# A change to a kernel

A Trainium2 kernel in Tile. Each change is traced through the code before it is run; then its result is given, and at the end why.

## The inputs

From the reference program:

~~~python
D_MODEL = 1024
BATCH = 1
SEQ = 512
DEPTH = 1
N_META = 16
ATTN_HEADS = 4
ATTN_DK = 64
ATTN_DV = 2 * ATTN_DK
ATTN_WIDTH = ATTN_HEADS * ATTN_DV
CONV_WIDTH = D_MODEL - ATTN_WIDTH
CONV_K = 3
MIX_WIDTH = ATTN_WIDTH + CONV_WIDTH
Q_COLS = ATTN_HEADS * 2 * ATTN_DK
K_COLS = Q_COLS
V_COLS = ATTN_WIDTH
IN_COLS = Q_COLS + K_COLS + V_COLS + 3 * CONV_WIDTH
Q_BLOCK = 128
REL_BUCKETS = 32
REL_MAX_DIST = 128
PEER_HEADS = 8
PEER_NKEYS = 128
PEER_N = PEER_NKEYS * PEER_NKEYS
PEER_DQ = 256
PEER_TOPK = 16
PEER_CHUNK = 256
DEEPNORM_ALPHA = (2 * DEPTH) ** 0.25
DEEPNORM_BETA = (8 * DEPTH) ** -0.25
LN_EPS = 1e-5
RMS_EPS = 1e-5
NEG_BIG = -1e30
kernel_name = "hymba_diffattn_shortconv_peer_deepnorm"
_first_inputs = setup_inputs
_narrow_inputs = setup_inputs
~~~

The reference program's inputs, by name, type and shape:

~~~text
x: float32 [1, 512, 1024]
meta_tokens: float32 [16, 1024]
ln_in_g: float32 [1024]
ln_in_b: float32 [1024]
rel_bias: float32 [32, 4]
w_in: float32 [1, 1024, 3072]
conv_w: float32 [1, 3, 512]
lambda_q1: float32 [1, 64]
lambda_k1: float32 [1, 64]
lambda_q2: float32 [1, 64]
lambda_k2: float32 [1, 64]
subln_g: float32 [1, 128]
w_out: float32 [1, 1024, 1024]
ln1_g: float32 [1, 1024]
ln1_b: float32 [1, 1024]
peer_w_q: float32 [1, 1024, 2048]
peer_sub_keys: float32 [1, 8, 2, 128, 128]
peer_u: float32 [1, 16384, 1024]
peer_v: float32 [1, 16384, 1024]
ln2_g: float32 [1, 1024]
ln2_b: float32 [1, 1024]
~~~

## The kernel

This version passes the check below. Parts that the changes do not touch are left out, as marked.

~~~python
import math
from contextlib import ExitStack
import numpy as np
import concourse.bass as bass
import concourse.tile as tile
from concourse import mybir
F32 = mybir.dt.float32
F16 = mybir.dt.float16
I32 = mybir.dt.int32
U32 = mybir.dt.uint32
AF = mybir.ActivationFunctionType
OP = mybir.AluOpType
AX = mybir.AxisListType
P = 128
D = 1024
KT = D // P
NM = 16
T = 512
NT = T // P
L = NM + T
H = 4
DK = 64
PH = 8
NK = 128
K = 16
ALPHA = 2.0 ** 0.25
EPS = 1e-5
NEG = -1e30
LAM0 = 0.8 - 0.6 * math.exp(0.0)
WS = 256.0
GS = 64.0
RW = 655
NB = 32
DT = 3
TD = DT * P
CT = 32
TB = 8
LAG = 3
LATE = 4
GG = 4
NSP = 36
NR = 20
SIDE = 3.1
def _bcast(ap, n):
    return bass.AP(tensor=ap.tensor, offset=ap.offset, ap=[[0, P], [1, n]])
def build(tc, A, out):
    nc = tc.nc
    V, S, G, PE, SY = nc.vector, nc.scalar, nc.gpsimd, nc.tensor, nc.sync
    PSUM, DRAM = bass.MemoryType.PSUM, bass.MemoryType.DRAM
    st = ExitStack()
    per = st.enter_context(tc.tile_pool(name="per", bufs=1))
    small = st.enter_context(tc.tile_pool(name="small", bufs=4))
    dram = st.enter_context(tc.tile_pool(name="dram", bufs=1, space=DRAM))
    psA = st.enter_context(tc.tile_pool(name="psA", bufs=2, space=PSUM))
    ps_ = st.enter_context(ExitStack())
    psB = ps_.enter_context(tc.tile_pool(name="psB", bufs=6, space=PSUM))
    def bank(dt=F32):
        return psB.tile([P, 512 if dt == F32 else 1024], dt, name="b" if dt == F32 else "bh", tag="b")
    def bankA():
        return psA.tile([P, 512], F32, name="pa")
    x1 = [per.tile([P, D], F32, name=f"x1_{i}") for i in range(NT)]
    tTh = per.tile([P, KT, L], F16, name="tTh")
    tTl = per.tile([P, KT, L], F16, name="tTl")
    ident = per.tile([P, P], F16, name="ident")
    mhalf = per.tile([P, 1], F32, name="mhalf")
    V.memset(mhalf, -0.5)
    def rstd(var, n, eps):
        ve = small.tile([P, 1], F32, name="ve")
        y = small.tile([P, 1], F32, name="ry")
        t = small.tile([P, 1], F32, name="rt")
        V.tensor_scalar(ve[:n], var, eps, None, op0=OP.add)
        G.tensor_tensor(y[:n], ve[:n], mhalf[:n], op=OP.pow)
        V.scalar_tensor_tensor(t[:n], y[:n], y[:n], ve[:n], op0=OP.mult, op1=OP.mult)
        V.tensor_scalar(t[:n], t[:n], -0.5, 1.5, op0=OP.mult, op1=OP.add)
        V.tensor_tensor(y[:n], y[:n], t[:n], op=OP.mult)
        return y
    def layer_norm(x, n, g, b, pool_add, act_norm=False, halves=None):
        stt = small.tile([P, 2, 6], F32, name="bst")
        mv = small.tile([P, 2], F32, name="bmv")
        for c in range(2):
            V.bn_stats(stt[:n, c, :], x[:n, c * 512:(c + 1) * 512])
        V.bn_aggr(mv[:n], stt[:n])
        r = rstd(mv[:n, 1:2], n, EPS)
        if halves:
            for c in range(2):
                cs = slice(c * 512, c * 512 + 512)
                y = x[:n, cs]
                V.tensor_scalar(y, y, mv[:n, 0:1], r[:n], op0=OP.subtract, op1=OP.mult)
                V.tensor_tensor(y, y, g[:n, cs], op=OP.mult)
                V.tensor_tensor(y, y, b[:n, cs], op=OP.add)
                halves(cs)
            return
        if act_norm:
            mr = small.tile([P, 1], F32, name="mr")
            V.scalar_tensor_tensor(mr[:n], mv[:n, 0:1], -1.0, r[:n], op0=OP.mult, op1=OP.mult)
            S.activation(x[:n], x[:n], AF.Identity, bias=mr[:n], scale=r[:n])
        else:
            V.tensor_scalar(x[:n], x[:n], mv[:n, 0:1], r[:n], op0=OP.subtract, op1=OP.mult)
        V.tensor_tensor(x[:n], x[:n], g[:n], op=OP.mult)
        (G if pool_add else V).tensor_tensor(x[:n], x[:n], b[:n], op=OP.add)
    def split(hi, lo, src, scale):
        S.activation(hi, src, AF.Copy, scale=scale)
        V.scalar_tensor_tensor(lo, src, scale, hi, op0=OP.mult, op1=OP.subtract)
    def split_pool(hi, lo, src, scale):
        S.activation(src, src, AF.Copy, scale=scale)
        S.activation(hi, src, AF.Copy)
        G.tensor_tensor(lo, src, hi, op=OP.subtract)
    rw = ExitStack()
    wst = rw.enter_context(tc.tile_pool(name="wst", bufs=3, side="right"))
    def split_rows(x, n, pool, lo_eng):
        xh = pool.tile([P, D], F16, name="xh")
        xl = pool.tile([P, D], F16, name="xl")
        S.activation(xh[:n], x[:n], AF.Copy)
        lo_eng.tensor_tensor(xl[:n], x[:n], xh[:n], op=OP.subtract)
        return xh, xl
    def rows_to_T(xs, n, c0, dve=False):
        for s, d in zip(xs, (tTh, tTl)):
            p = bank(F16).rearrange("p (k t) -> p k t", k=KT)
            for k in range(KT):
                PE.transpose(p[:, k, :n], s[:n, k * P:(k + 1) * P], ident[:n, :n])
            (S.copy if d is tTh and not dve else V.tensor_copy)(d[:, :, c0:c0 + n], p[:, :, :n])
    def load_w(src, nb, pool=False):
        wh = wst.tile([P, KT, 512], F16, name="wh")
        wl = wst.tile([P, KT, 512], F16, name="wl")
        for j in range(4):
            w = wst.tile([P, 2, 512], F32, name="w", bufs=4)
            s = slice(j * 2, j * 2 + 2)
            SY.dma_start(w, src[nb, :, s, :])
            (split_pool if pool else split)(wh[:, s, :], wl[:, s, :], w, WS)
        return wh, wl
    def mm3(o, lh, ll, rh, rl, nk, first=True, last=True):
        n = 0
        for k in range(nk):
            for a, b in ((lh, rh), (lh, rl), (ll, rh)):
                m = PE.matmul(o, a(k), b(k), start=first and n == 0, stop=last and n == 3 * nk - 1)
                n += 1
        return m
    def top16(o, oi, x, tmp):
        V.max(o[:, 0:8], x)
        V.max_index(oi[:, 0:8], o[:, 0:8], x)
        V.match_replace(out=tmp, in_to_replace=o[:, 0:8], in_values=x, imm_value=-3.0e38)
        V.max(o[:, 8:16], tmp)
        V.max_index(oi[:, 8:16], o[:, 8:16], tmp)
    with ExitStack() as s1:
        q = s1.enter_context(tc.tile_pool(name="q", bufs=1))
        lnv = [q.tile([P, D], F32, name=f"lnv{j}") for j in range(2)]
        xm = q.tile([NM, D], F32, name="xm", tag="gc")
        SY.dma_start(x1[0], A["x"][0:P, :])
        SY.dma_start(lnv[0], _bcast(A["ln_in_g"], D))
        SY.dma_start(lnv[1], _bcast(A["ln_in_b"], D))
        SY.dma_start(ident, A["ident"])
        SY.dma_start(x1[1], A["x"][P:2 * P, :])
        bias = [q.tile([P, L], F32, name=f"bias{h}") for h in range(H)]
        lam = q.tile([P, 1], F32, name="lam")
        ld = q.tile([P, 2], F32, name="ld")
        sg = q.tile([P, P], F32, name="sg")
        cw = q.tile([P, 4, 3], F32, name="cw")
        wk = s1.enter_context(tc.tile_pool(name="wk", bufs=2))
        lv = wk.tile([P, 4, DK], F32, name="lv", tag="y", bufs=1)
        qh = q.tile([P, H, T], F16, name="qh")
        ql = q.tile([P, H, T], F16, name="ql")
        kh = q.tile([P, H, L], F16, name="kh")
        kl = q.tile([P, H, L], F16, name="kl")
        vh = q.tile([P, NT, T], F16, name="vh")
        vl = q.tile([P, NT, T], F16, name="vl")
        vmh = q.tile([NM, T], F16, name="vmh")
        vml = q.tile([NM, T], F16, name="vml")
        mixh = q.tile([P, KT, T], F16, name="mixh")
        mixl = q.tile([P, KT, T], F16, name="mixl")
        gc = q.tile([P, 4, 2 + T], F32, name="gc", tag="gc")
        def projT(w, c, r0, r1):
            p = bank()
            cs = slice(c * P, (c + 1) * P)
            mm3(p[:, :r1 - r0], lambda k: w[0][:, k, cs], lambda k: w[1][:, k, cs],
                lambda k: tTh[:, k, r0:r1], lambda k: tTl[:, k, r0:r1], KT)
            return p[:, :r1 - r0]
        W = {}
        def tile_v(i):
            n = NM if i < 0 else P
            r0 = 0 if i < 0 else NM + i * P
            x = xm if i < 0 else x1[i]
            if i == 0:
                xh = wk.tile([P, D], F16, name="xh")
                xl = wk.tile([P, D], F16, name="xl")
                def half(cs):
                    S.activation(xh[:, cs], x[:, cs], AF.Copy)
                    V.tensor_tensor(xl[:, cs], x[:, cs], xh[:, cs], op=OP.subtract)
                layer_norm(x, n, *lnv, pool_add=False, halves=half)
                rows_to_T((xh, xl), n, r0)
            else:
                layer_norm(x, n, *lnv, pool_add=i > 1, act_norm=i > 0)
                rows_to_T(split_rows(x, n, wk, G if i > 1 else V), n, r0)
            if "v" not in W:
                W["v"] = load_w(A["w_in"], 2)
                SY.dma_start(xm, A["meta_tokens"])
                for k in range(2, NT):
                    SY.dma_start(x1[k], A["x"][k * P:(k + 1) * P, :])
            wv = W["v"]
            p = bank()
            mm3(p[:n], lambda k: tTh[:, k, r0:r0 + n], lambda k: tTl[:, k, r0:r0 + n],
                lambda k: wv[0][:, k, :], lambda k: wv[1][:, k, :], KT)
            if i < 0:
                split(vmh, vml, p[:n], 1.0 / WS)
            else:
                split(vh[:, i, :], vl[:, i, :], p[:n], 1.0 / WS)
        for i in (0, 1, 2, 3, -1):
            tile_v(i)
        wkk = load_w(A["w_in"], 1)
        oh = wk.tile([NB + 1, RW], F32, name="bkt", tag="lg")
        SY.dma_start(oh, A["bucket"])
        rb = wk.tile([NB + 1, H], F32, name="rb", bufs=1)
        V.memset(rb[NB:NB + 1, :], NEG)
        SY.dma_start(rb[:NB, :], A["rel_bias"])
        row = wk.tile([H, RW], F32, name="row", tag="lg")
        for c0, c1 in ((0, 512), (512, RW)):
            p = bank()
            PE.matmul(p[:H, :c1 - c0], rb, oh[:, c0:c1], start=True, stop=True)
            S.copy(row[:, c0:c1], p[:H, :c1 - c0])
        drow = dram.tile([H, RW], F32, name="drow")
        scr = dram.tile([H, P, RW], F32, name="scr")
        S.dma_start(drow, row)
        dr, sk = drow[:, :], scr[:, :, :]
        G.dma_start(scr, bass.AP(tensor=dr.tensor, offset=dr.offset, ap=[[RW, H], [0, P], [1, RW]]))
        for h in range(H):
            G.dma_start(bias[h], bass.AP(tensor=sk.tensor, offset=sk.offset + h * P * RW + 127,
                                         ap=[[RW - 1, P], [1, L]]))
        for j, n in enumerate(("lambda_q1", "lambda_k1", "lambda_q2", "lambda_k2")):
            SY.dma_start(lv[:, j, :], _bcast(A[n], DK))
        SY.dma_start(sg, _bcast(A["subln_g"], P))
        SY.dma_start(cw, A["conv_w"])
        wq_ = load_w(A["w_in"], 0)
        for h in range(H):
            split(kh[:, h, :NM], kl[:, h, :NM], projT(wkk, h, 0, NM), 1.0 / WS)
            split(kh[:, h, NM:], kl[:, h, NM:], projT(wkk, h, NM, L), 1.0 / WS)
        SY.dma_start(lnv[0], _bcast(A["ln1_g"], D))
        SY.dma_start(lnv[1], _bcast(A["ln1_b"], D))
        for i in range(NT):
            S.activation(x1[i], x1[i], AF.Copy, scale=ALPHA)
        for j in range(2):
            V.scalar_tensor_tensor(lv[:, 2 * j, :], lv[:, 2 * j, :], 1.0, lv[:, 2 * j + 1, :],
                                   op0=OP.mult, op1=OP.mult, accum_out=ld[:, j:j + 1])
        S.activation(ld, ld, AF.Exp)
        V.tensor_tensor(lam, ld[:, 0:1], ld[:, 1:2], op=OP.subtract)
        V.tensor_scalar(lam, lam, LAM0, None, op0=OP.add)
        V.tensor_scalar(sg, sg, 1.0 - LAM0, None, op0=OP.mult)
        for h in range(H):
            split(qh[:, h, :], ql[:, h, :], projT(wq_, h, NM, L), 1.0 / WS)
        def conv_gc(c):
            if c == 0:
                W["gc"] = load_w(A["w_in"], 4, pool=True)
            S.activation(gc[:, c, :2], projT(W["gc"], c, NM - 2, NM), AF.Copy, scale=1.0 / WS)
            S.activation(gc[:, c, 2:], projT(W["gc"], c, NM, L), AF.Copy, scale=1.0 / WS)
        def conv_z(c):
            if c == 0:
                W["z"] = load_w(A["w_in"], 5, pool=True)
            for s, r0, r1 in ((slice(0, 2), NM - 2, NM), (slice(2, 2 + T), NM, L)):
                V.scalar_tensor_tensor(gc[:, c, s], projT(W["z"], c, r0, r1), 1.0 / WS, gc[:, c, s],
                                       op0=OP.mult, op1=OP.mult)
        def conv_gb(c):
            if c == 0:
                W["gb"] = load_w(A["w_in"], 3, pool=True)
            y = wk.tile([P, T], F32, name="y", bufs=1)
            V.tensor_scalar(y, gc[:, c, 2:], cw[:, c, 2:3], None, op0=OP.mult)
            V.scalar_tensor_tensor(y, gc[:, c, 1:1 + T], cw[:, c, 1:2], y, op0=OP.mult, op1=OP.add)
            V.scalar_tensor_tensor(y, gc[:, c, :T], cw[:, c, 0:1], y, op0=OP.mult, op1=OP.add)
            V.scalar_tensor_tensor(y, projT(W["gb"], c, NM, L), 1.0 / WS, y, op0=OP.mult, op1=OP.mult)
            S.activation(mixh[:, 4 + c, :], y, AF.Copy)
            V.tensor_tensor(mixl[:, 4 + c, :], y, mixh[:, 4 + c, :], op=OP.subtract)
        def out_proj(i, nb):
            for b in range(2):
                if ("wo", b) not in W:
                    W["wo", b] = load_w(A["w_out"], b, pool=True)
            p = bank()
            w = W["wo", nb]
            ts = slice(i * P, (i + 1) * P)
            mm3(p, lambda k: mixh[:, k, ts], lambda k: mixl[:, k, ts],
                lambda k: w[0][:, k, :], lambda k: w[1][:, k, :], KT)
            c = slice(nb * 512, nb * 512 + 512)
            V.scalar_tensor_tensor(x1[i][:, c], p, 1.0 / WS, x1[i][:, c], op0=OP.mult, op1=OP.add)
            if nb == 1:
                last = i >= 2
                layer_norm(x1[i], P, *lnv, pool_add=not last, act_norm=not last)
                W["x", i] = split_rows(x1[i], P, wk, V if last else G)
        def out_T(i):
            rows_to_T(W["x", i], P, NM + i * P, dve=i == NT - 1)
            if i:
                S.activation(x1[i], x1[i], AF.Copy, scale=ALPHA)
        pp_, pt_, o_ = {}, {}, {}
        def att_a(i, h):
            c0 = 384 - P * i
            w = NM + P * (i + 1)
            lg = wk.tile([P, 2, L], F32, name="lg")
            qs = slice(i * P, (i + 1) * P)
            for m in range(2):
                r = slice(m * DK, (m + 1) * DK)
                for f0 in range(0, w, 512):
                    f1 = min(w, f0 + 512)
                    p = bankA()
                    mm3(p[:, :f1 - f0], lambda k: qh[r, h, qs], lambda k: ql[r, h, qs],
                        lambda k: kh[r, h, f0:f1], lambda k: kl[r, h, f0:f1], 1)
                    V.scalar_tensor_tensor(lg[:, m, f0:f1], p[:, :f1 - f0], DK ** -0.5,
                                           bias[h][:, c0 + f0:c0 + f1], op0=OP.mult, op1=OP.add)
            nm = small.tile([P, 2], F32, name="nm")
            z = small.tile([P, 2], F32, name="z")
            V.tensor_reduce(nm, lg[:, :, :w], axis=AX.X, op=OP.max, negate=True)
            for m in range(2):
                S.activation(lg[:, m, :w], lg[:, m, :w], AF.Exp, bias=nm[:, m:m + 1],
                             accum_out=z[:, m:m + 1])
            ph = wk.tile([P, 2, L], F16, name="ph", bufs=3)
            pl = wk.tile([P, 2, L], F16, name="pl")
            S.activation(ph[:, :, :w], lg[:, :, :w], AF.Copy)
            G.tensor_tensor(pl[:, :, :w], lg[:, :, :w], ph[:, :, :w], op=OP.subtract)
            pp_[i, h] = ph, pl, z
        def att_t(i, h):
            nb = i + 1
            ph, pl, z = pp_.pop((i, h))
            pT = wk.tile([P, 2, 2, NT, P], F16, name="pT")
            pTm = wk.tile([NM, 2, 2, P], F16, name="pTm")
            tm = bank(F16).rearrange("p (a m t) -> p a m t", a=4, m=2)
            for a, s in enumerate((ph, pl)):
                t = bank(F16).rearrange("p (m b t) -> p m b t", m=2, b=4)
                for m in range(2):
                    PE.transpose(tm[:NM, a, m, :], s[:, m, :NM], ident)
                    for b in range(nb):
                        PE.transpose(t[:, m, b, :], s[:, m, NM + b * P:NM + (b + 1) * P], ident)
                (S.copy if a == 0 else V.tensor_copy)(pT[:, a, :, :nb, :], t[:, :, :nb, :])
            S.copy(pTm, tm[:NM, :2])
            pt_[i, h] = pT, pTm, z
        def att_b(i, h):
            nb = i + 1
            pT, pTm, z = pt_.pop((i, h))
            po = bank()
            hs = slice(h * P, (h + 1) * P)
            for m in range(2):
                o = po[:, m * P:(m + 1) * P]
                mm3(o, lambda k: pTm[:, 0, m, :], lambda k: pTm[:, 1, m, :],
                    lambda k: vmh[:, hs], lambda k: vml[:, hs], 1, last=False)
                mm3(o, lambda k: pT[:, 0, m, k, :], lambda k: pT[:, 1, m, k, :],
                    lambda k: vh[:, k, hs], lambda k: vl[:, k, hs], nb, first=False)
            rz = small.tile([P, 2], F32, name="rz")
            V.reciprocal(rz, z)
            V.tensor_tensor(rz[:, 1:2], rz[:, 1:2], lam, op=OP.mult)
            o0 = wk.tile([P, P], F32, name="o0")
            o1 = wk.tile([P, P], F32, name="o1")
            V.tensor_scalar(o1, po[:, P:2 * P], rz[:, 1:2], None, op0=OP.mult)
            V.scalar_tensor_tensor(o0, po[:, :P], rz[:, 0:1], o1, op0=OP.mult, op1=OP.subtract)
            ss = small.tile([P, 1], F32, name="ss")
            V.scalar_tensor_tensor(o1, o0, 1.0 / P, o0, op0=OP.mult, op1=OP.mult, accum_out=ss)
            r = rstd(ss, P, EPS)
            V.scalar_tensor_tensor(o0, o0, r, sg, op0=OP.mult, op1=OP.mult)
            oh_ = wk.tile([P, 2, P], F16, name="ohl")
            S.activation(oh_[:, 0, :], o0, AF.Copy)
            V.tensor_tensor(oh_[:, 1, :], o0, oh_[:, 0, :], op=OP.subtract)
            o_[i, h] = oh_
        def att_c(i, h):
            oh_ = o_.pop((i, h))
            t = bank(F16)
            for a in range(2):
                PE.transpose(t[:, a * P:(a + 1) * P], oh_[:, a, :], ident)
            S.copy(mixh[:, h, i * P:(i + 1) * P], t[:, :P])
            V.tensor_copy(mixl[:, h, i * P:(i + 1) * P], t[:, P:2 * P])
        units = [(i, h) for i in range(NT) for h in range(H)]
        fill = [(f, (c,)) for f in (conv_gc, conv_z, conv_gb) for c in range(4)]
        fill += [(out_proj, (0, 0)), (out_proj, (0, 1)),
                 (out_proj, (1, 0)), (lambda: (out_proj(1, 1), out_T(0)), ())]
        att_a(*units[0])
        att_a(*units[1])
        for n, u in enumerate(units):
            if n + 2 < len(units):
                att_a(*units[n + 2])
            att_t(*u)
            if fill:
                f, args = fill.pop(0)
                f(*args)
            att_b(*u)
            if n:
                att_c(*units[n - 1])
        for i in range(2, NT):
            for nb in range(2):
                if (i, nb) == (NT - 1, 0):
                    att_c(*units[-1])
                out_proj(i, nb)
            out_T(i - 1)
        wqs = {0: load_w(A["w_q"], 0)}
        pq0 = [bank() for _ in range(4)]
        def pq_mm(w, pq, r0, r1):
            for c in range(4):
                cs = slice(c * P, (c + 1) * P)
                mm3(pq[c][:, r0:r1], lambda k: w[0][:, k, cs], lambda k: w[1][:, k, cs],
                    lambda k: tTh[:, k, NM + r0:NM + r1], lambda k: tTl[:, k, NM + r0:NM + r1], KT)
        pq_mm(wqs[0], pq0, 0, 384)
        out_T(NT - 1)
        pq_mm(wqs[0], pq0, 384, 512)
    per2 = st.enter_context(tc.tile_pool(name="per2", bufs=1))
    iot = per2.tile([P, NK], F16, name="iot", tag="g0")
    SY.dma_start(iot, A["iota"])
    svt = per2.tile([P, NT, PH, 2, K], F32, name="svt", tag="g1")
    sv = [svt[:, i] for i in range(NT)]
    iv = [per2.tile([P, PH, 2, K], U32, name=f"iv{i}") for i in range(NT)]
    gscr = dram.tile([P, NK // GG, DT * (P // CT), GG * CT], F32, name="gscr")
    ascr = dram.tile([NK, P, TD], F32, name="ascr")
    i16 = per2.tile([P, K, K], F16, name="i16")
    SY.dma_start(i16, A["iota16"])
    idx = per2.tile([P, P], I32, name="idx")
    gat = per2.tile([P, P], F32, name="gat")
    gact = per2.tile([P, P], F32, name="gact")
    acc = per2.tile([P, D], F32, name="acc")
    up = st.enter_context(tc.tile_pool(name="up", bufs=2))
    actp = st.enter_context(tc.tile_pool(name="actp", bufs=NR))
    lastu = [None]
    apair = [None]
    UHL = {}
    def u_load(n1):
        uf = up.tile([P, KT, NK], F32, name="uf", bufs=5)
        SY.dma_start(uf, A["uT"][n1])
        uh = up.tile([P, KT, NK], F16, name="uh", bufs=3)
        ul = up.tile([P, KT, NK], F16, name="ul", bufs=3)
        split(uh, ul, uf, WS)
        UHL[n1] = uh, ul
    def u_prod(n1):
        if n1 not in UHL:
            u_load(n1)
        uh, ul = UHL.pop(n1)
        p = bankA()
        lastu[0] = mm3(p[:, :TD], lambda k: uh[:, k, :], lambda k: ul[:, k, :],
                       lambda k: tTh[:, k, NM + P:], lambda k: tTl[:, k, NM + P:], KT)
        if n1 % 2 == 0:
            apair[0] = actp.tile([P, 2, TD], F32, name="act", bufs=NR // 2)
        a = apair[0][:, n1 % 2, :]
        S.activation(a, p[:, :TD], AF.Gelu, scale=1.0 / WS)
        return a
    ACT = {}
    def u_first(n1):
        if n1 not in UHL:
            u_load(n1)
        if n1 + 1 < NSP + NR:
            u_load(n1 + 1)
        ACT[n1] = u_prod(n1)
        if n1 < NSP:
            del ACT[n1]
            if n1 % 2:
                G.dma_start(ascr[n1 - 1:n1 + 1].rearrange("n p t -> p n t"), apair[0])
    with ExitStack() as s5:
        kp = s5.enter_context(tc.tile_pool(name="kp", bufs=1, side="right"))
        keyh = kp.tile([P, PH, 2, NK], F16, name="keyh")
        keyl = kp.tile([P, PH, 2, NK], F16, name="keyl")
        for hf in range(4):
            kf = kp.tile([P, 2, 2, NK], F32, name="kf")
            SY.dma_start(kf, A["keysT"][:, 2 * hf:2 * hf + 2])
            split(keyh[:, 2 * hf:2 * hf + 2], keyl[:, 2 * hf:2 * hf + 2], kf, WS)
        for nb in range(4):
            if nb < 3:
                wqs[nb + 1] = load_w(A["w_q"], nb + 1, pool=True)
            w = wqs.pop(nb)
            if nb == 0:
                pq = pq0
            else:
                pq = [bank() for _ in range(4)]
                pq_mm(w, pq, 0, 512)
            todo = []
            for hh in range(2):
                h = nb * 2 + hh
                pqh = kp.tile([P, 2, T], F16, name="pqh", bufs=2)
                pql = kp.tile([P, 2, T], F16, name="pql", bufs=2)
                for j in range(2):
                    split(pqh[:, j, :], pql[:, j, :], pq[2 * hh + j], 1.0 / WS)
                for i in range(NT):
                    ts = slice(i * P, (i + 1) * P)
                    p = bankA()
                    for j in range(2):
                        mm3(p[:, j * NK:(j + 1) * NK], lambda k: pqh[:, j, ts], lambda k: pql[:, j, ts],
                            lambda k: keyh[:, h, j, :], lambda k: keyl[:, h, j, :], 1)
                    sc = kp.tile([P, 2, NK], F32, name="sc", bufs=8)
                    S.activation(sc, p[:, :2 * NK].rearrange("p (j n) -> p j n", j=2), AF.Copy,
                                 scale=1.0 / WS)
                    todo.append((h, i, sc))
            for n, (h, i, sc) in enumerate(todo):
                if nb == 3 and n % 3 == 0:
                    u_first(n // 3)
                s2 = kp.tile([P, 2, NK], F32, name="s2", bufs=2)
# ... lines 481 to 483 left out
    gw = st.enter_context(tc.tile_pool(name="gw", bufs=LAG))
    tk = ExitStack()
    tkp = tk.enter_context(tc.tile_pool(name="tkp", bufs=1, side="right"))
    NC_ = 80
    def finish_topk(i):
        cand = tkp.tile([P, PH, NC_], F32, name="cand")
        c2 = tkp.tile([P, PH, NC_], F32, name="c2", tag="soh")
# ... lines 491 to 496 left out
        sc = tkp.tile([P, PH, K], F32, name="tsc")
        ci = tkp.tile([P, PH, K], U32, name="tci")
# ... lines 499 to 502 left out
        t = [tkp.tile([P, PH, K], U32, name=f"ti{j}") for j in range(2)]
        fs = tkp.tile([P, 4, PH, K], F32, name="tf", tag="cand")
        f = [fs[:, j] for j in range(4)]
        V.tensor_scalar(t[0], ci, 3, None, op0=OP.logical_shift_right)
        V.tensor_scalar(t[1], ci, 7, None, op0=OP.bitwise_and)
        V.tensor_copy(f[0], t[0])
        V.tensor_copy(f[1], t[1])
        V.scalar_tensor_tensor(f[2], f[0], 9.0, f[1], op0=OP.is_equal, op1=OP.mult)
        V.tensor_tensor(f[1], f[1], f[2], op=OP.subtract)
        V.tensor_scalar(f[3], f[0], 1.0, 8.0, op0=OP.is_equal, op1=OP.mult)
        ab = tkp.tile([P, 2, PH, K], F16, name="ab")
# ... lines 514 to 516 left out
        ivh = tkp.tile([P, PH, 2, K], F16, name="ivh")
        V.tensor_copy(ivh, iv[i])
        yield 2.0
        sel = [tkp.tile([P, PH, K], F16, name=f"sel{j}") for j in range(2)]
        for j in range(2):
            o = tkp.tile([P, PH, K, K], F16, name="soh", tag="soh")
# ... lines 523 to 530 left out
        d = tkp.tile([P, PH, K], F32, name="td")
        V.tensor_tensor(d, sc, sc[:, :, 0:1].to_broadcast([P, PH, K]), op=OP.subtract)
        S.activation(d, d, AF.Exp)
        z = tkp.tile([P, PH], F32, name="tz")
        V.tensor_reduce(z, d, axis=AX.X, op=OP.add)
        V.reciprocal(z, z)
        V.tensor_tensor(d, d, z.unsqueeze(2).to_broadcast([P, PH, K]), op=OP.mult)
# ... lines 538 to 544 left out
        gh = tkp.tile([P, 2, P], F16, name="gh")
# ... lines 546 to 552 left out
        gT = tkp.tile([P, 4, P, 2], F16, name="gT", bufs=2)
# ... lines 554 to 557 left out
        row = iot.unsqueeze(1).to_broadcast([P, TB, NK]).rearrange("p t (m e) -> p t m e", e=2)
        stg = None
        prev = []
        def expand(o1, rh, rl, stg, b0):
            for t0 in range(0, TB, 4):
                pg = bank()
                for tt in range(4):
                    for r, fl_ in ((rh, True), (rl, False)):
                        PE.matmul(pg[:, tt * NK:(tt + 1) * NK], r[:, t0 + tt, :], o1[:, t0 + tt, :],
                                  start=fl_, stop=not fl_)
                S.copy(stg[:, :, b0 + t0:b0 + t0 + 4].rearrange("p n t -> p t n"),
                       pg.rearrange("p (t n) -> p t n", t=4))
        def flush():
            c, b0, o1, rh, rl, stg = prev.pop(0)
            with tc.issue_after(lastu[0].ins):
                expand(o1, rh, rl, stg, b0)
            if b0 + TB == CT:
                G.dma_start(gscr[:, :, (i - 1) * (P // CT) + c, :], stg.rearrange("p (g j) t -> p g (j t)", j=GG))
        for c in range(P // CT):
            for b0 in range(0, CT, TB):
                if b0 == 0:
                    stg = tkp.tile([P, NK, CT], F32, name="stg", bufs=2)
                ts = slice(c * CT + b0, c * CT + b0 + TB)
                o1 = tkp.tile([P, TB, NK], F16, name="oh1", bufs=3)
                o2 = tkp.tile([P, TB, NK], F16, name="oh2", bufs=2)
                rh = tkp.tile([P, TB, NK], F16, name="rh", bufs=3)
                rl = tkp.tile([P, TB, NK], F16, name="rl", bufs=3)
# ... lines 585 to 597 left out
    def g_issue():
        j = issued[0]
        if j == P:
            return
        issued[0] += 1
        uv = gw.tile([P, 2 * D], F32, name="grow")
        G.indirect_dma_start(out=uv, out_offset=None, in_=A["peer_uv"],
                             in_offset=bass.IndirectOffsetOnAxis(ap=idx[:, j:j + 1], axis=0))
        pend.append((j, uv))
    def g_dot():
        j, uv = pend[0]
        c = gact[:, j:j + 1]
        V.scalar_tensor_tensor(uv[:, :D], uv[:, :D], 1.0, x1[0], op0=OP.mult, op1=OP.mult, accum_out=c)
        S.activation(c, c, AF.Gelu)
        S.activation(c, c, AF.Copy, scale=gat[:, j:j + 1])
    def g_acc():
        j, uv = pend.pop(0)
        c = gact[:, j:j + 1]
        if j == 0:
            V.tensor_scalar(acc, uv[:, D:], c, None, op0=OP.mult)
        else:
            V.scalar_tensor_tensor(acc, uv[:, D:], c, acc, op0=OP.mult, op1=OP.add)
        return j == P - 1
    turn = [0]
    def g_step(mv):
        last = False
        with tc.issue_after(mv.ins):
            if turn[0] % 2 == 0:
                g_dot()
            else:
                last = g_acc()
                g_issue()
        turn[0] += 1
        return last
    def side_work():
        for i in (1, 2, 3, 0):
            yield from finish_topk(i)
# ... lines 635 to 644 left out
    for _ in side:
        pass
    for _ in range(LAG):
# ... lines 648 to 650 left out
    psO = st.enter_context(tc.tile_pool(name="psO", bufs=1, space=PSUM))
    vp = st.enter_context(tc.tile_pool(name="vp", bufs=2, side="right"))
    po = [[psO.tile([P, 512], F32, name=f"po{i}{c}") for c in range(2)] for i in range(DT)]
    gb2 = [per2.tile([P, D], F32, name=f"ln2{j}", tag=f"g{j}") for j in range(2)]
# ... lines 655 to 669 left out
    def finish(i):
        x = x1[i]
        bs = small.tile([P, 2, 6], F32, name="bst")
        mv = small.tile([P, 2], F32, name="bmv")
# ... lines 674 to 680 left out
        mr = small.tile([P, 1], F32, name="mr")
# ... lines 682 to 695 left out
    GR, AL = {}, {}
    def load_g(gi):
        g = order[gi]
        GR[g] = vp.tile([P, DT * (P // CT), GG, CT], F32, name="gr")
        SY.dma_start(GR[g].rearrange("p c n t -> p (c n t)"), gscr[:, g].rearrange("p c m -> p (c m)"))
    def prep(k):
        n1 = seq[k]
        g, j = divmod(n1, GG)
        if n1 < NSP:
            if j % 2 == 0:
                AL[n1] = vp.tile([P, 2, TD], F32, name="aload")
                SY.dma_start(AL[n1], ascr[n1:n1 + 2].rearrange("n p t -> p n t"))
            ACT[n1] = AL[n1 - j % 2][:, j % 2, :]
        elif n1 >= NSP + NR:
            ACT[n1] = u_prod(n1)
    load_g(0)
    prep(0)
    for k, n1 in enumerate(seq):
# ... lines 714 to 719 left out
        vf = vp.tile([P, D], F32, name="vf", bufs=5)
        SY.dma_start(vf, A["vL"][n1])
        vh = vp.tile([P, D], F16, name="pvh", bufs=LATE)
        vl = vp.tile([P, D], F16, name="pvl", bufs=LATE)
        w = vp.tile([P, TD], F32, name="w")
        wh = vp.tile([P, TD], F16, name="wwh", bufs=LATE)
        wl = vp.tile([P, TD], F16, name="wwl", bufs=LATE)
        mv = V.tensor_tensor(w.rearrange("p (c t) -> p c t", t=CT), a.rearrange("p (c t) -> p c t", t=CT),
                             GR[g][:, :, j, :], op=OP.mult)
        S.activation(wh, w, AF.Copy)
        split(vh, vl, vf, WS)
        V.tensor_tensor(wl, w, wh, op=OP.subtract)
        if k < NK - LATE:
            for x, y, f in ((wh, vh, True), (wh, vl, False), (wl, vh, False)):
                for i in range(DT):
                    ts = slice(i * P, (i + 1) * P)
                    for c in range(2):
                        PE.matmul(po[i][c], x[:, ts], y[:, c * 512:(c + 1) * 512],
                                  start=f and k == 0, stop=False)
        else:
            late.append((wh, wl, vh, vl))
        gbud += (2 * P + 2) / (tot * GG * 0.975) * wgt(g)
        while gbud >= 1:
            gbud -= 1
            if g_step(mv):
                gbud = -1e9
                V.scalar_tensor_tensor(x1[0], x1[0], ALPHA, acc, op0=OP.mult, op1=OP.add)
                layer_norm(x1[0], P, *gb2, pool_add=True)
                SY.dma_start(out[0:P, :], x1[0])
    for i in range(DT):
        ts = slice(i * P, (i + 1) * P)
        for c in range(2):
            for k, (wh, wl, vh, vl) in enumerate(late):
                for x, y, l in ((wh, vh, False), (wh, vl, False), (wl, vh, True)):
                    PE.matmul(po[i][c], x[:, ts], y[:, c * 512:(c + 1) * 512],
                              start=False, stop=l and k == len(late) - 1)
        finish(i + 1)
    assert gbud < -1e6
    st.close()
def layout(inp):
    f = lambda n: np.asarray(inp[n])
    a = {}
    a["x"] = f("x")[0]
# ... lines 763 to 783 left out
    lg = 16 + (np.log(np.maximum(n, 1).astype(np.float32) / np.float32(16))
               / np.float32(math.log(8)) * np.float32(16)).astype(np.int32)
# ... lines 786 to 791 left out
def kernel(**inputs):
    import concourse.bacc as _bacc
    from concourse.bass_utils import run_bass_kernel_spmd as _run
    nc = _bacc.Bacc("TRN2", target_bir_lowering=False, num_devices=1)
    arrays = layout(inputs)
    aps = {k: nc.dram_tensor(k, a.shape, mybir.dt.from_np(a.dtype), kind="ExternalInput").ap()
           for k, a in arrays.items()}
    out = nc.dram_tensor("out_0_dram", (T, D), F32, kind="ExternalOutput").ap()
    with tile.TileContext(nc) as tc:
        build(tc, aps, out)
    r = _run(nc, [arrays], core_ids=[0])
    return r.results[0]["out_0_dram"].reshape(1, T, D)
~~~

## The check

Each version is built for the chip and then run in the instruction-level simulator with its race detector on. The run must end, and the outputs must be finite and agree with the reference within bounds. A version can fail by a data race, a semaphore race, a deadlock, NaN or inf, wrong values, a read of memory that it has not written, or a refusal by the build. The simulator fills memory that was never written with NaN and refuses most reads of bytes that still belong to an earlier tile. Tile gives a tile its slot at its first write; tiles of one tag take their slots in the order in which the code first writes them, while other ready work may be reordered; a deadlock over slots is found when the kernel is built.

## Change 1, to the kernel above

~~~diff
--- before.py
+++ after.py
@@ -74,44 +74,30 @@
         V.tensor_scalar(t[:n], t[:n], -0.5, 1.5, op0=OP.mult, op1=OP.add)
         V.tensor_tensor(y[:n], y[:n], t[:n], op=OP.mult)
         return y
-    def layer_norm(x, n, g, b, pool_add, act_norm=False, halves=None):
+    def layer_norm(x, n, g, b, halves=None):
         stt = small.tile([P, 2, 6], F32, name="bst")
         mv = small.tile([P, 2], F32, name="bmv")
         for c in range(2):
             V.bn_stats(stt[:n, c, :], x[:n, c * 512:(c + 1) * 512])
         V.bn_aggr(mv[:n], stt[:n])
         r = rstd(mv[:n, 1:2], n, EPS)
-        if halves:
-            for c in range(2):
-                cs = slice(c * 512, c * 512 + 512)
-                y = x[:n, cs]
-                V.tensor_scalar(y, y, mv[:n, 0:1], r[:n], op0=OP.subtract, op1=OP.mult)
-                V.tensor_tensor(y, y, g[:n, cs], op=OP.mult)
-                V.tensor_tensor(y, y, b[:n, cs], op=OP.add)
+        for c in range(2) if halves else (None,):
+            cs = slice(0, D) if c is None else slice(c * 512, c * 512 + 512)
+            y = x[:n, cs]
+            V.scalar_tensor_tensor(y, y, mv[:n, 0:1], g[:n, cs], op0=OP.subtract, op1=OP.mult)
+            V.scalar_tensor_tensor(y, y, r[:n], b[:n, cs], op0=OP.mult, op1=OP.add)
+            if halves:
                 halves(cs)
-            return
-        if act_norm:
-            mr = small.tile([P, 1], F32, name="mr")
-            V.scalar_tensor_tensor(mr[:n], mv[:n, 0:1], -1.0, r[:n], op0=OP.mult, op1=OP.mult)
-            S.activation(x[:n], x[:n], AF.Identity, bias=mr[:n], scale=r[:n])
-        else:
-            V.tensor_scalar(x[:n], x[:n], mv[:n, 0:1], r[:n], op0=OP.subtract, op1=OP.mult)
-        V.tensor_tensor(x[:n], x[:n], g[:n], op=OP.mult)
-        (G if pool_add else V).tensor_tensor(x[:n], x[:n], b[:n], op=OP.add)
     def split(hi, lo, src, scale):
         S.activation(hi, src, AF.Copy, scale=scale)
         V.scalar_tensor_tensor(lo, src, scale, hi, op0=OP.mult, op1=OP.subtract)
-    def split_pool(hi, lo, src, scale):
-        S.activation(src, src, AF.Copy, scale=scale)
-        S.activation(hi, src, AF.Copy)
-        G.tensor_tensor(lo, src, hi, op=OP.subtract)
     rw = ExitStack()
     wst = rw.enter_context(tc.tile_pool(name="wst", bufs=3, side="right"))
-    def split_rows(x, n, pool, lo_eng):
+    def split_rows(x, n, pool):
         xh = pool.tile([P, D], F16, name="xh")
         xl = pool.tile([P, D], F16, name="xl")
         S.activation(xh[:n], x[:n], AF.Copy)
-        lo_eng.tensor_tensor(xl[:n], x[:n], xh[:n], op=OP.subtract)
+        V.tensor_tensor(xl[:n], x[:n], xh[:n], op=OP.subtract)
         return xh, xl
     def rows_to_T(xs, n, c0, dve=False):
         for s, d in zip(xs, (tTh, tTl)):
@@ -119,14 +105,14 @@
             for k in range(KT):
                 PE.transpose(p[:, k, :n], s[:n, k * P:(k + 1) * P], ident[:n, :n])
             (S.copy if d is tTh and not dve else V.tensor_copy)(d[:, :, c0:c0 + n], p[:, :, :n])
-    def load_w(src, nb, pool=False):
+    def load_w(src, nb):
         wh = wst.tile([P, KT, 512], F16, name="wh")
         wl = wst.tile([P, KT, 512], F16, name="wl")
         for j in range(4):
             w = wst.tile([P, 2, 512], F32, name="w", bufs=4)
             s = slice(j * 2, j * 2 + 2)
             SY.dma_start(w, src[nb, :, s, :])
-            (split_pool if pool else split)(wh[:, s, :], wl[:, s, :], w, WS)
+            split(wh[:, s, :], wl[:, s, :], w, WS)
         return wh, wl
     def mm3(o, lh, ll, rh, rl, nk, first=True, last=True):
         n = 0
@@ -163,8 +149,8 @@
         kl = q.tile([P, H, L], F16, name="kl")
         vh = q.tile([P, NT, T], F16, name="vh")
         vl = q.tile([P, NT, T], F16, name="vl")
-        vmh = q.tile([NM, T], F16, name="vmh")
-        vml = q.tile([NM, T], F16, name="vml")
+        vm = q.tile([P, H, 2, P], F16, name="vm")
+        V.memset(vm, 0.0)
         mixh = q.tile([P, KT, T], F16, name="mixh")
         mixl = q.tile([P, KT, T], F16, name="mixl")
         gc = q.tile([P, 4, 2 + T], F32, name="gc", tag="gc")
@@ -185,24 +171,36 @@
                 def half(cs):
                     S.activation(xh[:, cs], x[:, cs], AF.Copy)
                     V.tensor_tensor(xl[:, cs], x[:, cs], xh[:, cs], op=OP.subtract)
-                layer_norm(x, n, *lnv, pool_add=False, halves=half)
+                layer_norm(x, n, *lnv, halves=half)
                 rows_to_T((xh, xl), n, r0)
             else:
-                layer_norm(x, n, *lnv, pool_add=i > 1, act_norm=i > 0)
-                rows_to_T(split_rows(x, n, wk, G if i > 1 else V), n, r0)
+                layer_norm(x, n, *lnv)
+                rows_to_T(split_rows(x, n, wk), n, r0)
             if "v" not in W:
                 W["v"] = load_w(A["w_in"], 2)
                 SY.dma_start(xm, A["meta_tokens"])
                 for k in range(2, NT):
                     SY.dma_start(x1[k], A["x"][k * P:(k + 1) * P, :])
             wv = W["v"]
+            a, b = tTh[:, :, r0:r0 + n], tTl[:, :, r0:r0 + n]
+            if i < 0:
+                a, b = (wk.tile([P, KT, P], F16, name=f"xrep{e}", tag=t) for e, t in enumerate(("xh", "xl")))
+                for d, s in ((a, tTh), (b, tTl)):
+                    S.copy(d.rearrange("p k (r t) -> p k r t", t=NM),
+                           s[:, :, :NM].unsqueeze(2).to_broadcast([P, KT, P // NM, NM]))
             p = bank()
-            mm3(p[:n], lambda k: tTh[:, k, r0:r0 + n], lambda k: tTl[:, k, r0:r0 + n],
+            mm3(p, lambda k: a[:, k, :], lambda k: b[:, k, :],
                 lambda k: wv[0][:, k, :], lambda k: wv[1][:, k, :], KT)
             if i < 0:
-                split(vmh, vml, p[:n], 1.0 / WS)
+                for m in range(2):
+                    o = lambda r: vm[r, :, m, :]
+                    f = lambda r: p[r].rearrange("p (h d) -> p h d", h=H)
+                    r = slice(m * 64, m * 64 + 64)
+                    S.activation(o(r), f(r), AF.Copy, scale=1.0 / WS)
+                    r = slice(m * 64 + 32, m * 64 + 64)
+                    V.scalar_tensor_tensor(o(r), f(r), 1.0 / WS, o(r), op0=OP.mult, op1=OP.subtract)
             else:
-                split(vh[:, i, :], vl[:, i, :], p[:n], 1.0 / WS)
+                split(vh[:, i, :], vl[:, i, :], p, 1.0 / WS)
         for i in (0, 1, 2, 3, -1):
             tile_v(i)
         wkk = load_w(A["w_in"], 1)
@@ -247,18 +245,18 @@
             split(qh[:, h, :], ql[:, h, :], projT(wq_, h, NM, L), 1.0 / WS)
         def conv_gc(c):
             if c == 0:
-                W["gc"] = load_w(A["w_in"], 4, pool=True)
+                W["gc"] = load_w(A["w_in"], 4)
             S.activation(gc[:, c, :2], projT(W["gc"], c, NM - 2, NM), AF.Copy, scale=1.0 / WS)
             S.activation(gc[:, c, 2:], projT(W["gc"], c, NM, L), AF.Copy, scale=1.0 / WS)
         def conv_z(c):
             if c == 0:
-                W["z"] = load_w(A["w_in"], 5, pool=True)
+                W["z"] = load_w(A["w_in"], 5)
             for s, r0, r1 in ((slice(0, 2), NM - 2, NM), (slice(2, 2 + T), NM, L)):
                 V.scalar_tensor_tensor(gc[:, c, s], projT(W["z"], c, r0, r1), 1.0 / WS, gc[:, c, s],
                                        op0=OP.mult, op1=OP.mult)
         def conv_gb(c):
             if c == 0:
-                W["gb"] = load_w(A["w_in"], 3, pool=True)
+                W["gb"] = load_w(A["w_in"], 3)
             y = wk.tile([P, T], F32, name="y", bufs=1)
             V.tensor_scalar(y, gc[:, c, 2:], cw[:, c, 2:3], None, op0=OP.mult)
             V.scalar_tensor_tensor(y, gc[:, c, 1:1 + T], cw[:, c, 1:2], y, op0=OP.mult, op1=OP.add)
@@ -269,7 +267,7 @@
         def out_proj(i, nb):
             for b in range(2):
                 if ("wo", b) not in W:
-                    W["wo", b] = load_w(A["w_out"], b, pool=True)
+                    W["wo", b] = load_w(A["w_out"], b)
             p = bank()
             w = W["wo", nb]
             ts = slice(i * P, (i + 1) * P)
@@ -278,9 +276,8 @@
             c = slice(nb * 512, nb * 512 + 512)
             V.scalar_tensor_tensor(x1[i][:, c], p, 1.0 / WS, x1[i][:, c], op0=OP.mult, op1=OP.add)
             if nb == 1:
-                last = i >= 2
-                layer_norm(x1[i], P, *lnv, pool_add=not last, act_norm=not last)
-                W["x", i] = split_rows(x1[i], P, wk, V if last else G)
+                layer_norm(x1[i], P, *lnv)
+                W["x", i] = split_rows(x1[i], P, wk)
         def out_T(i):
             rows_to_T(W["x", i], P, NM + i * P, dve=i == NT - 1)
             if i:
@@ -291,13 +288,14 @@
             w = NM + P * (i + 1)
             lg = wk.tile([P, 2, L], F32, name="lg")
             qs = slice(i * P, (i + 1) * P)
-            for m in range(2):
-                r = slice(m * DK, (m + 1) * DK)
-                for f0 in range(0, w, 512):
-                    f1 = min(w, f0 + 512)
-                    p = bankA()
-                    mm3(p[:, :f1 - f0], lambda k: qh[r, h, qs], lambda k: ql[r, h, qs],
-                        lambda k: kh[r, h, f0:f1], lambda k: kl[r, h, f0:f1], 1)
+            rs_ = [slice(m * DK, (m + 1) * DK) for m in range(2)]
+            for f0 in range(0, w, 512):
+                f1 = min(w, f0 + 512)
+                ps = [bankA() if f0 == 0 else bank() for _ in range(2)]
+                for e, (a, b) in enumerate(((qh, kh), (qh, kl), (ql, kh))):
+                    for r, p in zip(rs_, ps):
+                        PE.matmul(p[:, :f1 - f0], a[r, h, qs], b[r, h, f0:f1], start=e == 0, stop=e == 2)
+                for m, p in enumerate(ps):
                     V.scalar_tensor_tensor(lg[:, m, f0:f1], p[:, :f1 - f0], DK ** -0.5,
                                            bias[h][:, c0 + f0:c0 + f1], op0=OP.mult, op1=OP.add)
             nm = small.tile([P, 2], F32, name="nm")
@@ -306,25 +304,29 @@
             for m in range(2):
                 S.activation(lg[:, m, :w], lg[:, m, :w], AF.Exp, bias=nm[:, m:m + 1],
                              accum_out=z[:, m:m + 1])
-            ph = wk.tile([P, 2, L], F16, name="ph", bufs=3)
-            pl = wk.tile([P, 2, L], F16, name="pl")
-            S.activation(ph[:, :, :w], lg[:, :, :w], AF.Copy)
-            G.tensor_tensor(pl[:, :, :w], lg[:, :, :w], ph[:, :, :w], op=OP.subtract)
-            pp_[i, h] = ph, pl, z
+            ph = wk.tile([P, 2, T], F16, name="ph", bufs=3)
+            pl = wk.tile([P, 2, T], F16, name="pl")
+            pm = wk.tile([P, 2, 2, 2, NM], F16, name="pm", bufs=3)
+            lm = lg[:, :, :NM].unsqueeze(2).to_broadcast([P, 2, 2, NM])
+            S.activation(pm[:, :, :, 0, :], lm, AF.Copy)
+            V.tensor_tensor(pm[:, :, :, 1, :], lm, pm[:, :, :, 0, :], op=OP.subtract)
+            S.activation(ph[:, :, :w - NM], lg[:, :, NM:w], AF.Copy)
+            V.tensor_tensor(pl[:, :, :w - NM], lg[:, :, NM:w], ph[:, :, :w - NM], op=OP.subtract)
+            pp_[i, h] = ph, pl, pm, z
         def att_t(i, h):
             nb = i + 1
-            ph, pl, z = pp_.pop((i, h))
+            ph, pl, pm, z = pp_.pop((i, h))
             pT = wk.tile([P, 2, 2, NT, P], F16, name="pT")
-            pTm = wk.tile([NM, 2, 2, P], F16, name="pTm")
-            tm = bank(F16).rearrange("p (a m t) -> p a m t", a=4, m=2)
+            pTm = wk.tile([P, P], F16, name="pTm")
             for a, s in enumerate((ph, pl)):
                 t = bank(F16).rearrange("p (m b t) -> p m b t", m=2, b=4)
                 for m in range(2):
-                    PE.transpose(tm[:NM, a, m, :], s[:, m, :NM], ident)
                     for b in range(nb):
-                        PE.transpose(t[:, m, b, :], s[:, m, NM + b * P:NM + (b + 1) * P], ident)
+                        PE.transpose(t[:, m, b, :], s[:, m, b * P:(b + 1) * P], ident)
                 (S.copy if a == 0 else V.tensor_copy)(pT[:, a, :, :nb, :], t[:, :, :nb, :])
-            S.copy(pTm, tm[:NM, :2])
+            tm = bank(F16)
+            PE.transpose(tm[:, :P], pm.rearrange("p m r a t -> p (m r a t)"), ident)
+            S.copy(pTm, tm[:, :P])
             pt_[i, h] = pT, pTm, z
         def att_b(i, h):
             nb = i + 1
@@ -333,8 +335,7 @@
             hs = slice(h * P, (h + 1) * P)
             for m in range(2):
                 o = po[:, m * P:(m + 1) * P]
-                mm3(o, lambda k: pTm[:, 0, m, :], lambda k: pTm[:, 1, m, :],
-                    lambda k: vmh[:, hs], lambda k: vml[:, hs], 1, last=False)
+                PE.matmul(o, pTm, vm[:, h, m, :], start=True, stop=False)
                 mm3(o, lambda k: pT[:, 0, m, k, :], lambda k: pT[:, 1, m, k, :],
                     lambda k: vh[:, k, hs], lambda k: vl[:, k, hs], nb, first=False)
             rz = small.tile([P, 2], F32, name="rz")
@@ -360,35 +361,38 @@
             S.copy(mixh[:, h, i * P:(i + 1) * P], t[:, :P])
             V.tensor_copy(mixl[:, h, i * P:(i + 1) * P], t[:, P:2 * P])
         units = [(i, h) for i in range(NT) for h in range(H)]
-        fill = [(f, (c,)) for f in (conv_gc, conv_z, conv_gb) for c in range(4)]
-        fill += [(out_proj, (0, 0)), (out_proj, (0, 1)),
-                 (out_proj, (1, 0)), (lambda: (out_proj(1, 1), out_T(0)), ())]
+        conv = [(f, c) for f in (conv_gc, conv_z, conv_gb) for c in range(4)]
+        fill = [conv[2 * n:2 * n + 2] for n in range(4)] + [[c] for c in conv[8:]]
+        fill += [[(out_proj, 0, 0)], [(out_proj, 0, 1)], [(out_proj, 1, 0)],
+                 [(out_proj, 1, 1), (out_T, 0)], [(out_T, 1)], [(out_proj, 2, 0)], [(out_proj, 2, 1)], []]
+        wqs = {}
         att_a(*units[0])
         att_a(*units[1])
         for n, u in enumerate(units):
             if n + 2 < len(units):
                 att_a(*units[n + 2])
             att_t(*u)
-            if fill:
-                f, args = fill.pop(0)
+            for f, *args in fill[n]:
                 f(*args)
+            if n == 10:
+                wqs[0] = load_w(A["w_q"], 0)
             att_b(*u)
             if n:
                 att_c(*units[n - 1])
-        for i in range(2, NT):
-            for nb in range(2):
-                if (i, nb) == (NT - 1, 0):
-                    att_c(*units[-1])
-                out_proj(i, nb)
-            out_T(i - 1)
-        wqs = {0: load_w(A["w_q"], 0)}
-        pq0 = [bank() for _ in range(4)]
-        def pq_mm(w, pq, r0, r1):
-            for c in range(4):
+        pq0 = [None] * 4
+        def pq_mm(w, pq, r0, r1, cc=range(4)):
+            for c in cc:
+                if pq[c] is None:
+                    pq[c] = bank()
                 cs = slice(c * P, (c + 1) * P)
                 mm3(pq[c][:, r0:r1], lambda k: w[0][:, k, cs], lambda k: w[1][:, k, cs],
                     lambda k: tTh[:, k, NM + r0:NM + r1], lambda k: tTl[:, k, NM + r0:NM + r1], KT)
-        pq_mm(wqs[0], pq0, 0, 384)
+        out_T(2)
+        pq_mm(wqs[0], pq0, 0, 384, (0, 1))
+        att_c(*units[-1])
+        out_proj(3, 0)
+        out_proj(3, 1)
+        pq_mm(wqs[0], pq0, 0, 384, (2, 3))
         out_T(NT - 1)
         pq_mm(wqs[0], pq0, 384, 512)
     per2 = st.enter_context(tc.tile_pool(name="per2", bufs=1))
@@ -450,12 +454,12 @@
             split(keyh[:, 2 * hf:2 * hf + 2], keyl[:, 2 * hf:2 * hf + 2], kf, WS)
         for nb in range(4):
             if nb < 3:
-                wqs[nb + 1] = load_w(A["w_q"], nb + 1, pool=True)
+                wqs[nb + 1] = load_w(A["w_q"], nb + 1)
             w = wqs.pop(nb)
             if nb == 0:
                 pq = pq0
             else:
-                pq = [bank() for _ in range(4)]
+                pq = [None] * 4
                 pq_mm(w, pq, 0, 512)
             todo = []
             for hh in range(2):
@@ -744,7 +748,7 @@
             if g_step(mv):
                 gbud = -1e9
                 V.scalar_tensor_tensor(x1[0], x1[0], ALPHA, acc, op0=OP.mult, op1=OP.add)
-                layer_norm(x1[0], P, *gb2, pool_add=True)
+                layer_norm(x1[0], P, *gb2)
                 SY.dma_start(out[0:P, :], x1[0])
     for i in range(DT):
         ts = slice(i * P, (i + 1) * P)
~~~

### Trace

1. Hunks in order.
 - `layer_norm`: two `scalar_tensor_tensor` per slice replace subtract/scale, gain and bias; the ACT and Pool branches go.
 - `split_pool` removed, `split_rows` and `load_w` always on Vector.
 - `vmh`/`vml` `[NM, T]` become `vm [P, H, 2, P]`, zeroed.
 - `tile_v`: meta columns replicated eight times in `xrep0`/`xrep1` (tags `xh`, `xl`), then written to `vm`.
 - `att_a`: the two maps interleave on PE in two banks, second chunk from tag `b`; `ph`/`pl` lose meta columns, new `pm`.
 - `att_t`/`att_b`: one transpose for `pm`, one matmul against `vm`.
 - `fill` reordered; `w_q` block 0 loaded at n = 10; `pq0` banks taken lazily, in pairs.

2. `layer_norm`. First op gives (x − mean)·g, second gives that·r + b, equal to the old algebra. With `halves=None` the loop runs once with `slice(0, D)`; with `half` it runs for 0:512 and 512:1024 and calls `halves(cs)` after each. For `xm`, n = 16 and every operand is cut to `:n`. Scalars are `[n,1]` F32, tensors start at partition 0. All printed callers lost the removed keywords. `finish` is partly left out. This closes.

3. `split` in place of `split_pool`: hi = f16(w·256), lo = w·256 − hi, with `w` not rescaled. Same halves, and `w` has no later reader.

4. Meta replication. `rows_to_T` for i = −1 writes columns 0..15 of `tTh`/`tTl`; then `S.copy` reads `s[:, :, :NM].unsqueeze(2)` broadcast to [128, 8, 8, 16] and fills all 1024 elements of `xrep`. Tag `xh` holds 2048 B for both shapes, and with two slots `xrep0` needs the slot of tile 3, whose last readers are the earlier transposes. The matmul's output row is r·16 + t, so all 128 rows of `p` hold meta token (row mod 16). No unwritten row.

5. `vm`. For m = 0 rows 0..63 get hi, then rows 32..63 get p/256 − hi over hi, elementwise in place. For m = 1, rows 64..127 and 96..127. The Vector operands both start in one quadrant (32 or 96), and only one input is PSUM. Could ACT on rows 64..127 and Vector on rows 32..63 meet in one bank? They are different quadrants, which the Trainium skill's PSUM page says may be accessed together; Tile orders same-bank pairs besides. `V.memset(vm, 0.0)` supplies the other 64 rows of each `vm[:, h, m, :]`.

6. `pm` is [128, m 2, r 2, a 2, 16]: index m·64 + r·32 + a·16 + t. a = 0 is the fp16 part, a = 1 the remainder, both copied for r = 0, 1; all 128 columns written. After the transpose, row m·64 + r·32 + a·16 + t of `pTm` meets `vm` row with hi for r = 0, lo for r = 1, token t. The product is (ph+pl)(vh+vl), one small term more than before. Rows of the other map multiply zeros and are finite, being exponentials at most about 1. Row-for-row match; correct.

7. `ph`/`pl`: i = 0 has w = 144 and writes 128 columns, reads block 0; i = 3 has w = 528, writes 512, reads blocks 0..3. No gap.

8. `att_a` banks. i = 0..2 have one chunk (144, 272, 400); i = 3 has f0 = 0 and 512. For each chunk, row tile 0:64 writes `ps[0]` and 64:128 writes `ps[1]`. Do two row tiles share a bank? Two live tiles have separate banks, and a reused bank waits for the Vector reader. Each bank has its own `start=e == 0`, so neither clears the other's bits. In `att_b`, m = 1's start clears the bank's bits only after m = 0's group has ended; data stay.

9. `pl` has two slots while `att_a(n+2)` precedes `att_t(n)`, now written on Vector. Does the Vector write hold up Vector's `pT` copy? The slot is given at first write, so that write waits while `att_t(n)`, which depends on older tiles, is scheduled. `pm` and `ph` have three slots. The banks of `att_a(3, ·)` are read by the logits op, which does not need `pl`. No cycle.

10. `fill` has 4 + 4 + 8 = 16 entries for 16 units. n = 0 runs gc 0,1; n = 3 z 2,3; n = 7 gb 3. `out_proj(0,0)` at n = 8 follows `att_c` of unit 3 at n = 4; `out_proj(1,0)` at n = 10 follows unit 7 at n = 8; `out_proj(2,0)` at n = 13 follows unit 11 at n = 12. `out_T(0)` at n = 11 overwrites `tTh` after the last projection at n = 7. `xh` tiles: rows 0 (n = 9), 1 (n = 11), 2 (n = 14, after `out_T(0)`), 3 after `out_T(1)`; two slots suffice. `out_proj(3, ·)` follows `att_c(*units[-1])`.

11. Weights, three slots: v, k, q, gc, z, gb, wo0, wo1, wq0. wq0 at n = 10 takes gb's slot, last read at n = 7; block 1 takes wo0's, last read in `out_proj(3, 0)`. Both precede.

12. Tail banks, tag `b`, six slots: `pq0[0]`, `pq0[1]` stay live; `att_c` and the two `out_proj` banks come and go; then `pq0[2]`, `pq0[3]`, and two for `out_T(3)`. With both `out_T(3)` banks held together, the peak of held slots is 4 + 2 = 6. A strictly rotating allocator would hand `pq0[3]` the slot of `pq0[0]`, whose release needs `out_T(3)`; but slots come from a free pool, so a released one serves. The range 384:512 starts new groups after 0:384 ended, needing `tTh` up to row block 3, written by `out_T(NT - 1)`. Range 0:384 needs blocks 0..2, the last written by `out_T(2)` just before.

13. Space: `vm` 2048 B equals `vmh` + `vml`; `pm` adds 768 B, `ph`/`pl` save 320, `pTm` saves 1536. No growth.

14. No fault was found. The riskiest new access is `pq0[3]` taken with `pq0[0]` held, closed by the free-pool allocation against six slots; next comes the `pm`/`vm` row pairing, closed by the zeroing memset and the matching index in step 6. The forecast is a pass.

Verdict before the run: it passes the check (chance of passing: 82 in 100).

### Result

The version passed the check. It also gave the right result on a Trainium2 chip.

## Why change 1 passed

A near version failed with a data race:

~~~text
PsumBankConflict: PSUM bank conflict (core 0): PE WRITE(b_1076) and the earlier PE WRITE(b_1076) both use PSUM bank 7, partitions 0-31, and nothing orders them: the earlier instruction is PE instruction #1218 and engine PE is only synchronized with PE instructions through #1024. PSUM collision: two Tensor Engine matmuls from different row tiles (stationary operands at SBUF partitions 0 and 64, tiling mode 64x128) write the same PSUM bank quadrant (partitions 0-127 and 0-127) without ordering. The PE array runs different row tiles of one tiling mode concurrently; on trn2 this is NRT error 1004 (PSUM_COLLISION) at 4 or more fp32 columns per matmul and silently wrong sums at 1-2 columns.
[cut]
~~~

From that version to this one:

~~~diff
--- before.py
+++ after.py
@@ -150,5 +150,6 @@
         vh = q.tile([P, NT, T], F16, name="vh")
         vl = q.tile([P, NT, T], F16, name="vl")
-        vm = q.tile([P, T], F16, name="vm")
+        vm = q.tile([P, H, 2, P], F16, name="vm")
+        V.memset(vm, 0.0)
         mixh = q.tile([P, KT, T], F16, name="mixh")
         mixl = q.tile([P, KT, T], F16, name="mixl")
@@ -192,8 +193,11 @@
                 lambda k: wv[0][:, k, :], lambda k: wv[1][:, k, :], KT)
             if i < 0:
-                S.activation(vm, p, AF.Copy, scale=1.0 / WS)
-                for r in (32, 96):
-                    r = slice(r, r + 32)
-                    V.scalar_tensor_tensor(vm[r], p[r], 1.0 / WS, vm[r], op0=OP.mult, op1=OP.subtract)
+                for m in range(2):
+                    o = lambda r: vm[r, :, m, :]
+                    f = lambda r: p[r].rearrange("p (h d) -> p h d", h=H)
+                    r = slice(m * 64, m * 64 + 64)
+                    S.activation(o(r), f(r), AF.Copy, scale=1.0 / WS)
+                    r = slice(m * 64 + 32, m * 64 + 64)
+                    V.scalar_tensor_tensor(o(r), f(r), 1.0 / WS, o(r), op0=OP.mult, op1=OP.subtract)
             else:
                 split(vh[:, i, :], vl[:, i, :], p, 1.0 / WS)
@@ -332,6 +336,5 @@
             for m in range(2):
                 o = po[:, m * P:(m + 1) * P]
-                r = slice(m * 64, m * 64 + 64)
-                PE.matmul(o, pTm[r, :], vm[r, hs], start=True, stop=False)
+                PE.matmul(o, pTm, vm[:, h, m, :], start=True, stop=False)
                 mm3(o, lambda k: pT[:, 0, m, k, :], lambda k: pT[:, 1, m, k, :],
                     lambda k: vh[:, k, hs], lambda k: vl[:, k, hs], nb, first=False)
~~~

The weakest place is the meta matmul in `att_b`, where both maps accumulate into different columns of one bank, `po` (128 of its 512 columns each). The passing line is `PE.matmul(o, pTm, vm[:, h, m, :], start=True, stop=False)`: all 128 partitions form the contraction for m = 0 and m = 1, so neither is a half-height row tile. `V.memset(vm, 0.0)` and the `vm[r, :, m, :]` writes make the other map's 64 rows contribute zero.

The near version used `r = slice(m * 64, m * 64 + 64)` with `pTm[r, :]` and `vm[r, hs]`. Its message reports stationary operands at partitions 0 and 64, mode 64x128, both writing `b_1076`. The part shown names no source line, but this is the only PE line that differs. `att_a` also uses row tiles 0 and 64, but gives each its own bank from `ps`.

The deciding rule is in the message and the PSUM page: different row tiles must not write one bank quadrant at the same time. In the near code, 3·nb full-height matmuls stood between the two; the checker still counted the pair as unordered. The original kernel contracted 16 partitions from partition 0 for both maps, so its row tile was the same. The near version's outcome on a chip: not run.

The trace in hindsight. Step 6 carries the decisive facts: rows of the other map "multiply zeros", and the map's own rows match index for index. Step 8 asks "Do two row tiles share a bank?" but applies it to `att_a` alone; for `att_b` it treats only the accumulation bits, so the full-height contraction is never named as what avoids the conflict. Step 14 puts the main risk on `pq0[3]`, and steps 9 and 12 lean on how the builder allocates slots; the pass settles that this build found no slot deadlock. The reported chip run, not the simulator, supports the correct result on the chip.

To carry over. When matmuls are split or packed by partition rows, list for every PSUM bank the start partitions of the stationary operands writing it; two different row tiles of one tiling mode in one bank quadrant conflict unless ordered, whereas full-height operands padded with written zeros avoid the row tiles.
